# Batch-norm plus ReLU re-laid out on flattened (batch, channel) rows, with per-row parameters replicated by one matmul

A Trainium2 kernel in Tile, reviewed for correctness before it was run.

## The reference

~~~python
import numpy as np
def setup_inputs():
    batch, channels, h, w = 32, 128, 32, 32
    return {
        "x": np.random.randn(batch, channels, h, w).astype(np.float32),
        "gamma": np.ones(channels, dtype=np.float32),
        "beta": np.zeros(channels, dtype=np.float32),
        "running_mean": np.zeros(channels, dtype=np.float32),
        "running_var": np.ones(channels, dtype=np.float32),
        "eps": 1e-5,
    }
def reference(x: np.ndarray, gamma: np.ndarray, beta: np.ndarray,
              running_mean: np.ndarray, running_var: np.ndarray, eps: float) -> np.ndarray:
    normalized = (x - running_mean[None, :, None, None]) / np.sqrt(running_var[None, :, None, None] + eps)
    scaled = normalized * gamma[None, :, None, None] + beta[None, :, None, None]
    return np.maximum(scaled, 0).astype(np.float32)
import numpy as _np_drawn
_drawn = setup_inputs
def setup_inputs():
    _np_drawn.random.seed(153192932)
    return _drawn()
~~~

## The kernel before

This version passed the check below.

~~~python
from contextlib import ExitStack
import concourse.bass as bass
import concourse.tile as tile
from concourse import bass_utils, mybir
from concourse._compat import with_exitstack
@with_exitstack
def kernel_body(
    ctx: ExitStack,
    tc: tile.TileContext,
    x: bass.AP,
    gamma: bass.AP,
    beta: bass.AP,
    running_mean: bass.AP,
    running_var: bass.AP,
    eps: bass.AP,
    out: bass.AP,
):
    nc = tc.nc
    B, C, H, W = x.shape
    HW = H * W
    assert C == nc.NUM_PARTITIONS, f"expected {nc.NUM_PARTITIONS} channels, got {C}"
    x3 = x.rearrange("b c h w -> b c (h w)")
    out3 = out.rearrange("b c h w -> b c (h w)")
    f32 = mybir.dt.float32
    NBMAX = 2
    n_tiles = B // NBMAX
    sizes = [NBMAX] * n_tiles
    scalar_tiles = (1, 3, 5, 7)
    splits = {0: 2, 1: 2}
    BUFS = 16
    SEPARATE_PSUM = True
    FIRST_PIECES = (256, HW - 256)
    params = ctx.enter_context(tc.tile_pool(name="params", bufs=1))
    eps_t = params.tile([C, 1], f32)
    nc.vector.memset(eps_t, float(eps))
    prow = params.tile([1, 4 * C], f32)
    one_t = params.tile([1, 1], f32)
    nc.vector.memset(one_t, 1.0)
    data = ctx.enter_context(tc.tile_pool(name="data", bufs=BUFS))
    tiles = {}
    for i in (0,) + scalar_tiles:
        tiles[i] = data.tile([C, NBMAX, HW], f32, name="t")
    def emit_input(i, t, engine):
        nsp = splits.get(i, 1)
        step = NBMAX // nsp
        b0 = i * NBMAX
        for j in range(nsp):
            engine.dma_start(
                out=t[:, j * step : (j + 1) * step],
                in_=x3[b0 + j * step : b0 + (j + 1) * step].transpose([1, 0, 2]),
            )
    nc.gpsimd.dma_start(out=prow[0:1, 3 * C : 4 * C], in_=running_var[None, :])
    nc.gpsimd.dma_start(out=prow[0:1, 0 * C : 1 * C], in_=gamma[None, :])
    nc.gpsimd.dma_start(out=prow[0:1, 2 * C : 3 * C], in_=running_mean[None, :])
    nc.gpsimd.dma_start(out=prow[0:1, 1 * C : 2 * C], in_=beta[None, :])
    emit_input(0, tiles[0], nc.sync)
    for i in scalar_tiles:
        emit_input(i, tiles[i], nc.scalar)
    pp = ctx.enter_context(tc.tile_pool(name="pp", bufs=1, space=bass.MemoryType.PSUM))
    if SEPARATE_PSUM:
        pcols = [pp.tile([C, 1], f32, name=f"p{k}") for k in range(4)]
    else:
        pc = pp.tile([C, 4], f32)
        pcols = [pc[:, k : k + 1] for k in range(4)]
    for k in (3, 0, 2, 1):
        nc.tensor.matmul(
            pcols[k],
            prow[0:1, k * C : (k + 1) * C],
            one_t[0:1, 0:1],
            start=True,
            stop=True,
        )
    g_col, b_col, mu_col, var_col = pcols
    std_t = params.tile([C, 1], f32)
    nc.scalar.activation(
        out=std_t,
        in_=var_col,
        func=mybir.ActivationFunctionType.Sqrt,
        bias=eps_t[:, 0:1],
        scale=1.0,
    )
    rstd_t = params.tile([C, 1], f32)
    nc.vector.reciprocal(out=rstd_t, in_=std_t)
    scale_t = params.tile([C, 1], f32)
    nc.vector.tensor_mul(out=scale_t, in0=g_col, in1=rstd_t)
    ms_t = params.tile([C, 1], f32)
    nc.vector.tensor_mul(out=ms_t, in0=mu_col, in1=scale_t)
    bias_t = params.tile([C, 1], f32)
    nc.vector.tensor_sub(out=bias_t, in0=b_col, in1=ms_t)
    out_ring = {}
    n_out = [0]
    def relu_store(t, b, img, c0, c1):
        nc.scalar.activation(
            out=t[:, img : img + 1, c0:c1],
            in_=t[:, img : img + 1, c0:c1],
            func=mybir.ActivationFunctionType.Relu,
            bias=bias_t[:, 0:1],
            scale=scale_t[:, 0:1],
        )
        eng = out_ring.get(n_out[0], nc.scalar)
        n_out[0] += 1
        eng.dma_start(
            out=out3[b : b + 1, :, c0:c1].transpose([1, 0, 2]),
            in_=t[:, img : img + 1, c0:c1],
        )
    for i, nb in enumerate(sizes):
        b0 = i * NBMAX
        if i in tiles:
            t = tiles.pop(i)
        else:
            t = data.tile([C, NBMAX, HW], f32, name="t")
            emit_input(i, t, nc.sync)
        if i == 0:
            c0 = 0
            for w in FIRST_PIECES:
                relu_store(t, b0, 0, c0, c0 + w)
                c0 += w
            for img in range(1, nb):
                relu_store(t, b0 + img, img, 0, HW)
        else:
            nc.scalar.activation(
                out=t[:, :nb],
                in_=t[:, :nb],
                func=mybir.ActivationFunctionType.Relu,
                bias=bias_t[:, 0:1],
                scale=scale_t[:, 0:1],
            )
            nc.scalar.dma_start(out=out3[b0 : b0 + nb].transpose([1, 0, 2]), in_=t[:, :nb])
_INS = ['x', 'gamma', 'beta', 'running_mean', 'running_var', 'eps']
_OUTS = [((32, 128, 32, 32), 'float32')]
_NUMBERS = {'eps': 1e-05}
def kernel(**inputs):
    import numpy as _np
    import concourse.bacc as _bacc
    import concourse.tile as _tile
    from concourse import mybir as _mybir
    from concourse.bass_utils import run_bass_kernel_spmd as _run
    nc = _bacc.Bacc("TRN2", target_bir_lowering=False, num_devices=1)
    arrays, args = {}, []
    for name in _INS:
        if name in _NUMBERS:
            args.append(_NUMBERS[name])
            continue
        a = _np.ascontiguousarray(inputs[name])
        if a.dtype.kind in "iu":
            a = a.astype(_np.int64)
        arrays[f"in_{name}_dram"] = a
        args.append(nc.dram_tensor(f"in_{name}_dram", a.shape, _mybir.dt.from_np(a.dtype), kind="ExternalInput").ap())
    for i, (shape, dtype) in enumerate(_OUTS):
        dt = _mybir.dt.from_np(_np.dtype(dtype))
        args.append(nc.dram_tensor(f"out_{i}_dram", shape, dt, kind="ExternalOutput").ap())
    with _tile.TileContext(nc) as tc:
        kernel_body(tc, *args)
    r = _run(nc, [arrays], core_ids=[0])
    got = tuple(r.results[0][f"out_{i}_dram"] for i in range(len(_OUTS)))
    return got[0]
~~~

## The change

The rewrite flattens batch and channel into 4096 rows and gives each partition sixteen consecutive rows, so that every input and output DMA moves one contiguous 32 KiB run per partition. A channel then depends on the partition modulo 8 and on the row within the partition. The four parameter vectors are loaded as an [8, 4, 16] tile and spread over 128 partitions by one matmul against a 0/1 replication matrix. Scale and bias become [128, 16] tables, and one ScalarE activation per row slot applies the affine step and the ReLU in place before the store.

~~~diff
--- before.py
+++ after.py
@@ -2,8 +2,12 @@
 import concourse.bass as bass
 import concourse.tile as tile
 from concourse import bass_utils, mybir
 from concourse._compat import with_exitstack
+F32 = mybir.dt.float32
+ACTF = mybir.ActivationFunctionType
+J = 16
+PIECES = ((0, 8), (8, 16))
 @with_exitstack
 def kernel_body(
     ctx: ExitStack,
     tc: tile.TileContext,
@@ -17,116 +21,67 @@
 ):
     nc = tc.nc
     B, C, H, W = x.shape
     HW = H * W
-    assert C == nc.NUM_PARTITIONS, f"expected {nc.NUM_PARTITIONS} channels, got {C}"
-    x3 = x.rearrange("b c h w -> b c (h w)")
-    out3 = out.rearrange("b c h w -> b c (h w)")
-    f32 = mybir.dt.float32
-    NBMAX = 2
-    n_tiles = B // NBMAX
-    sizes = [NBMAX] * n_tiles
-    scalar_tiles = (1, 3, 5, 7)
-    splits = {0: 2, 1: 2}
-    BUFS = 16
-    SEPARATE_PSUM = True
-    FIRST_PIECES = (256, HW - 256)
+    P = nc.NUM_PARTITIONS
+    assert C % J == 0 and P % (C // J) == 0 and (B * C) % (P * J) == 0
+    Q = C // J
+    T = B * C // (P * J)
+    xr = x.rearrange("b c h w -> (b c) (h w)").rearrange("(t p j) w -> t p j w", p=P, j=J)
+    outr = out.rearrange("b c h w -> (b c) (h w)").rearrange("(t p j) w -> t p j w", p=P, j=J)
+    data = ctx.enter_context(tc.tile_pool(name="data", bufs=1))
     params = ctx.enter_context(tc.tile_pool(name="params", bufs=1))
-    eps_t = params.tile([C, 1], f32)
+    psum = ctx.enter_context(tc.tile_pool(name="psum", bufs=1, space=bass.MemoryType.PSUM))
+    tiles = []
+    for t in range(T):
+        for a, b in PIECES:
+            xt = data.tile([P, b - a, HW], F32, name=f"x{t}_{a}")
+            nc.sync.dma_start(out=xt, in_=xr[t, :, a:b, :])
+            tiles.append((t, a, b, xt))
+    raw = params.tile([Q, 4, J], F32, name="raw")
+    for k, src in enumerate((running_var, gamma, running_mean, beta)):
+        nc.scalar.dma_start(out=raw[:, k, :], in_=src.rearrange("(q j) -> q j", j=J))
+    eps_t = params.tile([P, 1], F32, name="eps_t")
     nc.vector.memset(eps_t, float(eps))
-    prow = params.tile([1, 4 * C], f32)
-    one_t = params.tile([1, 1], f32)
-    nc.vector.memset(one_t, 1.0)
-    data = ctx.enter_context(tc.tile_pool(name="data", bufs=BUFS))
-    tiles = {}
-    for i in (0,) + scalar_tiles:
-        tiles[i] = data.tile([C, NBMAX, HW], f32, name="t")
-    def emit_input(i, t, engine):
-        nsp = splits.get(i, 1)
-        step = NBMAX // nsp
-        b0 = i * NBMAX
-        for j in range(nsp):
-            engine.dma_start(
-                out=t[:, j * step : (j + 1) * step],
-                in_=x3[b0 + j * step : b0 + (j + 1) * step].transpose([1, 0, 2]),
+    rep = params.tile([Q, P // Q, Q], F32, name="rep")
+    nc.gpsimd.memset(rep, 1.0)
+    nc.gpsimd.affine_select(
+        out=rep,
+        in_=rep,
+        compare_op=mybir.AluOpType.is_equal,
+        fill=0.0,
+        base=0,
+        pattern=[[0, P // Q], [-1, Q]],
+        channel_multiplier=1,
+    )
+    cols = psum.tile([P, 4, J], F32, name="cols")
+    nc.tensor.matmul(
+        cols.rearrange("p k j -> p (k j)"),
+        rep.rearrange("q r s -> q (r s)"),
+        raw.rearrange("q k j -> q (k j)"),
+        start=True,
+        stop=True,
+    )
+    std_t = params.tile([P, J], F32, name="std_t")
+    nc.scalar.activation(out=std_t, in_=cols[:, 0, :], func=ACTF.Sqrt, bias=eps_t[:, 0:1], scale=1.0)
+    rstd_t = params.tile([P, J], F32, name="rstd_t")
+    nc.vector.reciprocal(out=rstd_t, in_=std_t)
+    scale_t = params.tile([P, J], F32, name="scale_t")
+    nc.vector.tensor_mul(out=scale_t, in0=cols[:, 1, :], in1=rstd_t)
+    ms_t = params.tile([P, J], F32, name="ms_t")
+    nc.vector.tensor_mul(out=ms_t, in0=cols[:, 2, :], in1=scale_t)
+    bias_t = params.tile([P, J], F32, name="bias_t")
+    nc.vector.tensor_sub(out=bias_t, in0=cols[:, 3, :], in1=ms_t)
+    for t, a, b, xt in tiles:
+        for j in range(a, b):
+            nc.scalar.activation(
+                out=xt[:, j - a, :],
+                in_=xt[:, j - a, :],
+                func=ACTF.Relu,
+                bias=bias_t[:, j : j + 1],
+                scale=scale_t[:, j : j + 1],
             )
-    nc.gpsimd.dma_start(out=prow[0:1, 3 * C : 4 * C], in_=running_var[None, :])
-    nc.gpsimd.dma_start(out=prow[0:1, 0 * C : 1 * C], in_=gamma[None, :])
-    nc.gpsimd.dma_start(out=prow[0:1, 2 * C : 3 * C], in_=running_mean[None, :])
-    nc.gpsimd.dma_start(out=prow[0:1, 1 * C : 2 * C], in_=beta[None, :])
-    emit_input(0, tiles[0], nc.sync)
-    for i in scalar_tiles:
-        emit_input(i, tiles[i], nc.scalar)
-    pp = ctx.enter_context(tc.tile_pool(name="pp", bufs=1, space=bass.MemoryType.PSUM))
-    if SEPARATE_PSUM:
-        pcols = [pp.tile([C, 1], f32, name=f"p{k}") for k in range(4)]
-    else:
-        pc = pp.tile([C, 4], f32)
-        pcols = [pc[:, k : k + 1] for k in range(4)]
-    for k in (3, 0, 2, 1):
-        nc.tensor.matmul(
-            pcols[k],
-            prow[0:1, k * C : (k + 1) * C],
-            one_t[0:1, 0:1],
-            start=True,
-            stop=True,
-        )
-    g_col, b_col, mu_col, var_col = pcols
-    std_t = params.tile([C, 1], f32)
-    nc.scalar.activation(
-        out=std_t,
-        in_=var_col,
-        func=mybir.ActivationFunctionType.Sqrt,
-        bias=eps_t[:, 0:1],
-        scale=1.0,
-    )
-    rstd_t = params.tile([C, 1], f32)
-    nc.vector.reciprocal(out=rstd_t, in_=std_t)
-    scale_t = params.tile([C, 1], f32)
-    nc.vector.tensor_mul(out=scale_t, in0=g_col, in1=rstd_t)
-    ms_t = params.tile([C, 1], f32)
-    nc.vector.tensor_mul(out=ms_t, in0=mu_col, in1=scale_t)
-    bias_t = params.tile([C, 1], f32)
-    nc.vector.tensor_sub(out=bias_t, in0=b_col, in1=ms_t)
-    out_ring = {}
-    n_out = [0]
-    def relu_store(t, b, img, c0, c1):
-        nc.scalar.activation(
-            out=t[:, img : img + 1, c0:c1],
-            in_=t[:, img : img + 1, c0:c1],
-            func=mybir.ActivationFunctionType.Relu,
-            bias=bias_t[:, 0:1],
-            scale=scale_t[:, 0:1],
-        )
-        eng = out_ring.get(n_out[0], nc.scalar)
-        n_out[0] += 1
-        eng.dma_start(
-            out=out3[b : b + 1, :, c0:c1].transpose([1, 0, 2]),
-            in_=t[:, img : img + 1, c0:c1],
-        )
-    for i, nb in enumerate(sizes):
-        b0 = i * NBMAX
-        if i in tiles:
-            t = tiles.pop(i)
-        else:
-            t = data.tile([C, NBMAX, HW], f32, name="t")
-            emit_input(i, t, nc.sync)
-        if i == 0:
-            c0 = 0
-            for w in FIRST_PIECES:
-                relu_store(t, b0, 0, c0, c0 + w)
-                c0 += w
-            for img in range(1, nb):
-                relu_store(t, b0 + img, img, 0, HW)
-        else:
-            nc.scalar.activation(
-                out=t[:, :nb],
-                in_=t[:, :nb],
-                func=mybir.ActivationFunctionType.Relu,
-                bias=bias_t[:, 0:1],
-                scale=scale_t[:, 0:1],
-            )
-            nc.scalar.dma_start(out=out3[b0 : b0 + nb].transpose([1, 0, 2]), in_=t[:, :nb])
+        nc.scalar.dma_start(out=outr[t, :, a:b, :], in_=xt)
 _INS = ['x', 'gamma', 'beta', 'running_mean', 'running_var', 'eps']
 _OUTS = [((32, 128, 32, 32), 'float32')]
 _NUMBERS = {'eps': 1e-05}
 def kernel(**inputs):
~~~

## The check

The check is the build for the chip, then a run in the instruction-level simulator with its race detector on. The run must end, and the outputs must be finite and agree with the reference within bounds. The ways it can end:

A. it passes
B. a data race: two accesses to the same memory (SBUF, PSUM or DRAM) that nothing orders, a PSUM bank conflict among them
C. a semaphore race: a wait that different increments can meet, or an increment or clear that is not ordered with a wait and can change what the wait sees
D. deadlock or hang: instructions wait on each other for ever, whether the build finds the cycle, the simulator stops, or the run times out
E. NaN or inf turns up in an output or on the way
F. wrong values: finite, but they differ from the reference by more than the check allows
G. a read of memory that was never written or still holds another tile's data, or an access out of bounds
H. the build refuses the kernel: no space, an operand or instruction that the hardware rules do not allow, or a check of the builder such as low-precision accumulation
I. the chip stops the program with an error

## The review, before the run

**Layout.** With `J = 16`, `Q` is 8 and `T` is 4096 / 2048 = 2. Row `t*2048 + p*16 + j` has channel `(16p + j) mod 128 = 16*(p mod 8) + j`. The `t` term drops out because 2048 is a multiple of 128. `raw[q, k, j]` holds parameter `k` at channel `16q + j`, so partition `p` needs row `p mod 8` of `raw`.

`rep` is [8, 16, 8]. The affine value is `q - s`, from `channel_multiplier=1` and `pattern=[[0, P // Q], [-1, Q]]`. `is_equal` keeps the 1.0 where `s == q`, and `fill=0.0` goes elsewhere. Flattened, column `p = 8r + s` selects `q = p mod 8`, which is the row needed.

The load and the store use the same view, so the output lands where the input came from. The test's parameters are uniform over channels and would not expose a mapping slip, but the mapping is correct anyway.

**Parameter order.** The loads run `(running_var, gamma, running_mean, beta)`. The reads are `cols[:, 0, :]` under Sqrt, then 1 for gamma, 2 for the mean and 3 for beta. These agree.

**Matmul.** The operands are lhsT [8, 128], rhs [8, 64] and output [128, 64] fp32, which is 256 bytes in one bank. It is a single group with `start=True`, so no stale accumulation can occur. Every byte of `raw` is written by four DMAs on disjoint `k`, and `rep` is written in full by the memset. Each sum is one value times 1.0 plus seven exact zeros from finite data. The earlier version already used fp32 matmuls to move parameters.

**PSUM access.** TensorE writes `cols`, then ScalarE reads slice 0. VectorE reads slices 1 to 3 only after `reciprocal`, which needs `std_t` from ScalarE. The same-bank accesses therefore form a chain. Each VectorE instruction has at most one PSUM input, and GpSimd touches only `rep` in SBUF. All operands start at partition 0, so the different-quadrant hazard does not arise.

**Capacity and slots.** Four data tiles with distinct names take 8 × 1024 × 4 = 32 KiB each per partition, 128 KiB in total. The parameter tiles add only a few KiB, against about 208 KiB usable. Every tag is allocated once with `bufs=1`, so no slot is reused and no slot deadlock can form.

**In-place compute and stores.** Each `xt[:, j - a, :]` is read and written by one activation with identical access patterns. Both pieces have indices 0 to 7 after subtracting `a`. The store of `xt` reads all eight slices. Tile derives its wait on the activations, and theirs on the load, from the tile accesses. The kernel has no hand-written semaphore.

**DRAM.** The pieces (0, 8) and (8, 16) interleave in address but share no byte. The previous version also stored interleaved column pieces of one image and passed. DMA counts are small: four loads, four parameter loads and four stores. Each data DMA moves 128 runs of 32 KiB, far below the per-engine descriptor limit.

**Numerics.** The formula is unchanged: `rstd` is the reciprocal of Sqrt(var + eps), and `bias = beta - mean * scale`. The ScalarE page of the Trainium skill reports Sqrt measured within 58 ULP, harmless at fp32 tolerances. The variance is 1, so no NaN or division by zero arises.

**Operand rules.** Bias and scale are [128, 1] fp32 slices of `bias_t` and `scale_t`, a form the earlier version used. Sqrt reads a [128, 16] PSUM slice and writes SBUF. `rearrange` on whole tiles merges contiguous free dimensions only.

**Least trusted place.** The `affine_select` call is new here: an in-place select with `is_equal`, a zero-step pattern dimension and a three-dimensional tile. A builder restriction there would refuse the kernel, and an inverted sense of `fill` would give wrong or non-finite scales. Read with the usual meaning, keep where true and fill where false, it is right. The matmul must also wait on four parameter DMAs and GpSimd, which Tile derives.

Chances: A 90%, B 1.5%, C 0.5%, D 1%, E 1%, F 1.5%, G 1%, H 3%, I 0.5%.

Forecast: A.

## The result

The version passed the check. It also gave the right result on a Trainium2 chip.

## Which parts matter

Each of these was run through the same check:

- the change without its part at lines 21 to 128 (from `assert C == nc.NUM_PARTITIONS, f"expected {nc.NUM_PARTITIONS} channels`) of the kernel before: passed the check

## Why

The version passed the check and gave the right result on a chip. The one run with a part left out puts the old body back beside four new constants that it does not use. It passed too, which says nothing about any single new line, so what follows rests on the code.

**Data tiles.** `name=f"x{t}_{a}"` gives four names for two trips of `t` and two pieces. Each tile is 8 × 1024 × 4 bytes, or 32 KiB per partition, so all of `x` stays resident in 128 KiB and no slot is reused. Separate output tiles of the same size would need 256 KiB, more than the chip's 224 KiB per partition (not run).

**In-place step.** Each activation reads and writes the same slice, `xt[:, j - a, :]`. The store `out=outr[t, :, a:b, :], in_=xt` reads the whole tile, so Tile makes it wait for all eight activations. Writing `xt[:, j, :]` would index slots 8 to 15 of an eight-slot tile in the second piece (not run).

**Load and store views.** `xr` and `outr` are cut by the same rearrangement, so each row returns to its own address. Random `x` would expose a disagreement between the two views.

**Replication matrix.** The `affine_select` value is `q - s`, and `is_equal` keeps 1.0 where `s == q`. Each column of `rep` has exactly one 1.0. With `pattern=[[0, P // Q], [1, Q]]` the value would be `q + s`, zero only at `q = s = 0`. Most columns would then be empty, gamma would arrive as 0, and those partitions would write zeros: finite and wrong (not run).

**PSUM.** One matmul with `start=True` fills all 64 columns of `cols` in one bank. Without that flag, stale written-bits could make it accumulate onto old data. ScalarE reads slice 0 into `std_t`. VectorE's first read of `cols` is the `tensor_mul` that needs `rstd_t`, hence `std_t`. The two engines therefore never read the bank together. Each VectorE instruction takes at most one PSUM input.

**Uninitialised bytes.** Four DMAs write `raw[:, k, :]` for k = 0 to 3, and the memset covers all of `rep`. A missing parameter load would leave bytes that were never written for the matmul to read (not run).

**What the evidence does not settle.** The test has gamma and variance all one, mean and beta all zero. Any one-hot `rep` gives the same tables, so assigning `q = p // 16` in place of `p mod 8` would still pass. So would exchanging gamma with variance, or mean with beta, in the load order (none of these was run). The channel map `16*(p mod 8) + j` and the four-way order are right by derivation from the code. No run shown tests the map, and the pass tests the order only so far as variance and gamma must fill the first two slots and mean and beta the last two. Nor do values of only 0 and 1 test how exactly the fp32 matmul carries a general parameter.

## On a chip

A simulator pass alone leaves open whether the chip's own timing and arithmetic agree; here the result shown says that a Trainium2 run was right as well. Nothing shown covers parameters that differ between channels, on the simulator or on the chip.

## The review in hindsight

The forecast was right. It rested on working the row index out to channel `16*(p mod 8) + j`, matching `rep` to it (with these inputs the check needs no more than one 1.0 in each column of `rep`), and then closing capacity (128 KiB), slots (one use per name) and PSUM order (VectorE behind `std_t`) each by a line.

It noted that uniform parameters "would not expose a mapping slip". It did not carry that over to the load order, where exchanging gamma with variance or mean with beta would be just as invisible. It checked the order by reading, and the reading was right.

One small step is loose: it said an inverted `fill` would give "wrong or non-finite scales". With these inputs each column would sum seven ones, giving a variance of 7 and a gamma of 7. The scale would be about 2.65, wrong but finite.

## What to carry to other kernels

When a kernel changes which partition holds which channel, derive the channel from partition and slot index, and check the replication matrix and the parameter slices against it by hand. Then ask whether the test inputs could tell a wrong map from a right one; with constant parameters a pass does not confirm the map, and a mean and beta of zero leave the bias arithmetic untested as well. When all of the data is kept resident, add up the bytes per partition and confirm that there is a slot for every tile, through its own name as here or through `bufs` as in the version before.
